# A change to a kernel

A Trainium2 kernel in raw Bass. Each change is traced through the code before it is run; then its result is given, and at the end why.

## The inputs

From the reference program:

~~~python
D_MODEL = 1024
BATCH = 1
SEQ = 512
DEPTH = 2
CHUNK = 64
EPS = 1e-6
ROPE_THETA = 10000.0
MASK_VALUE = -1e30
A_HEADS = 8
A_KV_HEADS = 2
A_HEAD_DIM = 64
A_WIDTH = A_HEADS * A_HEAD_DIM
A_KV_WIDTH = A_KV_HEADS * A_HEAD_DIM
WINDOW = 128
WINDOW_CHUNKS = WINDOW // CHUNK
B_GROUPS = 8
B_GROUP_DIM = 64
B_WIDTH = B_GROUPS * B_GROUP_DIM
B_BLOCK = 128
C_HEADS = 4
C_KEY_DIM = 128
C_VAL_DIM = 128
C_WIDTH = C_HEADS * C_KEY_DIM
N_BRANCH = 3
BRANCH_WIDTH = 512
IN_SIZES = (A_WIDTH, A_KV_WIDTH, A_KV_WIDTH, A_WIDTH,
            B_WIDTH, B_WIDTH, B_WIDTH,
            C_WIDTH, C_WIDTH, C_WIDTH, C_WIDTH,
            N_BRANCH * D_MODEL)
IN_WIDTH = sum(IN_SIZES)
SPLIT_IDX = tuple(int(i) for i in np.cumsum(IN_SIZES)[:-1])
kernel_name = "hybrid_swa_gmlp_hgrn2_block"
_drawn_inputs = setup_inputs
def setup_inputs(seed: int = 0) -> dict:
    key = jax.random.key(seed)
    ks = jax.random.split(key, 16)
    f32 = jnp.float32
    x = jax.random.normal(ks[0], (BATCH, SEQ, D_MODEL), f32)
    offsets = jax.random.randint(ks[1], (BATCH, 1), 0, 1024, dtype=jnp.int32)
    positions = (offsets + jnp.arange(SEQ, dtype=jnp.int32)[None, :]).astype(jnp.int32)
    w_in = jax.random.normal(ks[2], (DEPTH, D_MODEL, IN_WIDTH), f32) * D_MODEL ** -0.5
    b_merge = jax.random.normal(ks[3], (DEPTH, N_BRANCH, D_MODEL), f32) * 0.1
    w_branch = jax.random.normal(ks[4], (DEPTH, N_BRANCH, BRANCH_WIDTH, D_MODEL), f32) * BRANCH_WIDTH ** -0.5
    w_out = jax.random.normal(ks[5], (DEPTH, D_MODEL, D_MODEL), f32) * (0.5 * D_MODEL ** -0.5)
    norm_g = 1.0 + 0.05 * jax.random.normal(ks[6], (DEPTH, D_MODEL), f32)
    final_g = 1.0 + 0.05 * jax.random.normal(ks[7], (D_MODEL,), f32)
    attn_sinks = 0.5 * jax.random.normal(ks[8], (DEPTH, A_HEADS), f32)
    sp_w = jax.random.normal(ks[9], (DEPTH, B_GROUPS, B_BLOCK, B_BLOCK), f32) * (0.5 * B_BLOCK ** -0.5)
    sp_b = 1.0 + 0.1 * jax.random.normal(ks[10], (DEPTH, B_GROUPS, B_BLOCK), f32)
    sp_ln_g = 1.0 + 0.05 * jax.random.normal(ks[11], (DEPTH, B_WIDTH), f32)
    sp_ln_b = 0.05 * jax.random.normal(ks[12], (DEPTH, B_WIDTH), f32)
    hgrn_lb = jax.random.normal(ks[13], (DEPTH, C_WIDTH), f32)
    hgrn_norm_g = 1.0 + 0.05 * jax.random.normal(ks[14], (DEPTH, C_WIDTH), f32)
    return {"x": x, "positions": positions, "w_in": w_in, "b_merge": b_merge,
            "w_branch": w_branch, "w_out": w_out, "norm_g": norm_g, "final_g": final_g,
            "attn_sinks": attn_sinks, "sp_w": sp_w, "sp_b": sp_b, "sp_ln_g": sp_ln_g,
            "sp_ln_b": sp_ln_b, "hgrn_lb": hgrn_lb, "hgrn_norm_g": hgrn_norm_g}
def setup_inputs(seed=0):
    import zlib
    import numpy as np
    out = dict(_drawn_inputs(seed))
    spreads = {}
    factors = {'b_merge': 5.188,
     'attn_sinks': 62.35,
     'sp_b': 3.819,
     'sp_ln_g': 21.896,
     'sp_ln_b': 22.33,
     'hgrn_norm_g': 5.009}
    for name, (base, spread) in spreads.items():
        noise = np.random.default_rng([zlib.crc32(name.encode()), seed]).standard_normal(out[name].shape)
        drawn = base * np.exp(spread * noise) if base else spread * noise
        out[name] = __import__('jax').numpy.asarray(drawn.astype(out[name].dtype))
    for name, factor in factors.items():
        out[name] = (out[name] * factor).astype(out[name].dtype)
    return out
~~~

## The kernel

This version passes the check below. Parts that the changes do not touch are left out, as marked.

~~~python
from contextlib import ExitStack
import numpy as np
import concourse.bass as bass
from concourse import mybir
DEPTH, T, D = 2, 512, 1024
P = 128
KT = D // P
TB = T // P
A_HEADS, HD = 8, 64
EPS = 1e-6
ROPE_THETA = 10000.0
MASK_VALUE = -1e30
AQ, AK, AV, AG, BU, BV, BG, CQ, CF, CI, CG, MG = (
    int(v) for v in np.cumsum([0, 512, 128, 128, 512, 512, 512, 512, 512, 512, 512, 512]))
UC = 256
KB = 1024
UNITS = ([("q", 0), ("q", 1), ("k", 0), ("v", 0)]
         + [(k, p) for p in range(2) for k in ("cf", "cq", "ci")]
         + [("bv", 0), ("bv", 1), ("ag", 0), ("ag", 1), ("bu", 0), ("bu", 1)]
         + [("bg", 0), ("bg", 1), ("cg", 0), ("cg", 1)]
         + [(k, p * 3 + n) for p in range(4) for n in range(3) for k in ("merge", "mix")]
         + [("out", o) for o in range(4)])
NU = len(UNITS)
JOBS = [(u, t) for u in range(NU) for t in range(1 if UNITS[u][0] in ("k", "v") else 2)]
NJ = len(JOBS)
KIND = [UNITS[u][0] for u, _ in JOBS]
FIRST = {UNITS[u]: n for n, (u, t) in enumerate(JOBS) if t == 0}
JOBS_TO = [max(n for n, (v, _) in enumerate(JOBS) if v == u) + 1 for u in range(NU)]
BY_VECTOR = ("cf", "cq", "ag", "bu", "bg", "cg", "merge", "mix", "out")
EVAC_NO = []
# ... lines 31 to 33 left out
SG_JOBS = [n for n in range(NJ) if KIND[n] in ("ag", "bu", "bg", "cg")]
GATE_JOBS = [n for n in SG_JOBS if KIND[n] != "bu"]
BRANCH = {"ag": 0, "bg": 1, "cg": 2}
LEVELS = 7
DIAG = (12, 25)
PAIRS = ((0,), (1, 2), (3, 4), (5, 6))
ATTN = 7
LATE = {0: 2, 1: 2, 3: 4, 4: 5}
ROPE_AT = (2, 3, 3, 4, 5)
E_POOL, E_VEC, E_OUT = (3, 7), (0, 1, 2, 4, 5, 6), (0, 1, 2, 3, 4, 5, 7, 6)
NJP = 3
WB, RB = 2, 3
assert NU % WB == 0 and NU % RB == 0
def constants():
    c = np.zeros((P, P + 8 * LEVELS + 8), np.float32)
# ... lines 49 to 56 left out
    o = P + 8 * LEVELS
    freq = np.float32(ROPE_THETA) ** (-np.arange(0, HD, 2, dtype=np.float32) / np.float32(HD))
    c[:, o] = np.tile(freq, P // (HD // 2))
    c[:, o + 1] = np.where(np.arange(P) % HD < HD // 2, -2.0, 2.0)
    return c
def build(nc, x, positions, w_in, b_merge, w_branch, w_out, norm_g, final_g, attn_sinks, sp_w, sp_b,
          sp_ln_g, sp_ln_b, hgrn_lb, hgrn_norm_g, consts, out):
    f32, f32r, i32 = mybir.dt.float32, mybir.dt.float32r, mybir.dt.int32
    ALU = mybir.AluOpType
    ACT = mybir.ActivationFunctionType
    AX = mybir.AxisListType.X
    SCALE = HD ** -0.5
    NC_ = consts.shape[1]
    ctx = ExitStack()
    with ctx:
        base = [-(-nc.sbuf_base // 32) * 32]
        def region(kib):
            at = base[0]
            base[0] += int(kib * KB)
            return at
        def at(name, shape, offset, dt=f32):
            return nc.alloc_sbuf_tensor_at(name, shape, dt, offset=offset)
        XT = at("xT", [P, KT, T], region(16))
        HH = at("h_hi", [P, KT, T], r_hh := region(16), f32r)
        HL = at("h_lo", [P, KT, T], region(16), f32r)
        r_raw = region(8 * RB)
        RAW = at("w_raw", [P, RB, KT * UC], r_raw)
        WLO = at("w_lo", [P, RB, KT * UC], r_raw, f32r)
        WHI = at("w_hi", [P, WB, KT * UC], region(8 * WB), f32r)
        r_brh, r_brl = region(24), region(24)
        BRH = at("branch_hi", [P, 3, 4, T], r_brh, f32r)
        BRL = at("branch_lo", [P, 3, 4, T], r_brl, f32r)
        OX = at("branch_out", [P, 3, 4, T], r_brh)
        r_ob, r_oc3 = r_brh + 8 * KB, r_brh + 22 * KB
        SPW = at("sp_w_rows", [P, 8, P], r_ob)
        LNG = at("ln_g", [P, T], r_ob + 4 * KB)
        LNB = at("ln_b", [P, T], r_ob + 6 * KB)
        SPB = at("sp_b_rows", [P, 4, P], r_oc3)
        PR = at("probs", [P, 2, TB, P], r_brl)
        VF = at("v_a_features", [P, T], r_brl)
        VA = at("v_a", [P, TB, P], r_brl + 4 * KB)
        KP = at("k_rot", [P, T], r_brl + 6 * KB)
        BC = [at(f"decay_cum{p}", [P, 2, T], r_brl + (8 + 8 * p) * KB) for p in range(2)]
        KK = [at(f"key_c{p}", [P, 2, T], r_brl + (12 + 8 * p) * KB) for p in range(2)]
        r_scr = region(40)
        YH = at("y_hi", [P, KT, T], r_scr, f32r)
        YL = at("y_lo", [P, KT, T], r_scr + 16 * KB, f32r)
        GM = at("merge_gate", [P, 2, 2, T], r_scr + 32 * KB)
        XTOK = at("x_tokens", [P, TB, D], r_scr)
        QP = at("q_rot", [P, 4, T], r_scr)
        GV = at("gelu_v", [P, TB, T], r_scr)
        PT = at("probsT", [P, 2, T], r_scr + 8 * KB)
        WT = at("sp_wT", [P, 8, P], r_scr + 8 * KB)
        QC = [at(f"query_c{p}", [P, 2, T], r_scr + (12 + 4 * p) * KB) for p in range(2)]
        VC = at("v_c", [P, TB, T], r_scr + 20 * KB)
        XL = [at(f"level_ops{b}", [P, 2 * T], r_scr + (28 + 4 * b) * KB) for b in range(2)]
        KHT = at("k_hatT", [P, 2, 3, P], r_scr + 36 * KB)
        VB = at("v_a_even", [P, TB, P], r_scr + 36 * KB)
        E = [at(f"decay{b}", [P, 2 * T], region(4)) for b in range(2)]
        SS = at("sum_sq", [P, T], base[0] - 2 * KB)
        QS = at("q_halves_swapped", [P, 3, T], base[0] - 8 * KB)
        r_at = region(4)
        AT = at("attnT", [P, 2, T], r_at)
        R1 = at("rope_cos", [P, T], r_at)
        R2 = at("rope_sin", [P, T], r_at + 2 * KB)
        TP = at("product", [P, 2, T], r_at)
        ST = at("state", [P, 2, 3, P], region(3))
        r_sg = region(4)
        SG = at("gate", [P, 2, T], r_sg)
        QR = at("q_raw", [P, 3, T], r_sg)
        TT = at("full", [P, 2, T], r_tt := region(4))
        KS = at("k_groups_swapped", [P, T], r_tt + 2 * KB)
        CST = at("consts", [P, NC_], region(NC_ * 4 / KB))
        ONE = at("ones", [P, P], region(0.5))
        RS = at("rstd", [P, T], region(2))
        COS = at("cos", [P, T], region(2))
        SIN = at("sin", [P, T], region(2))
        base[0] = -(-base[0] // 32) * 32
        small = at("small", [P, 260], region(1040 / KB))
        assert DEPTH == 2
        assert base[0] <= nc.sbuf_usable_end, (base[0], nc.sbuf_usable_end)
        VL = small[:, 0:96].rearrange("p (l c) -> p l c", l=2)
        VC48 = small[:, 96:144]
        SK, NSK = small[:, 152:160], small[:, 160:168]
        MX, NM, SM, ES, DN, RD = (small[:, 168 + 8 * c:176 + 8 * c].rearrange("p (h t) -> p h t", h=2)
                                  for c in range(6))
        BS = small[:, 216:240].rearrange("p (b s) -> p b s", b=4)
        MV = small[:, 240:248].rearrange("p (b s) -> p b s", b=4)
        RL = small[:, 248:252]
        EP = small[:, 252:253]
        PIH = small[:, 253:254]
        RT = small[:, 254:258]
        VR = at("vec_rows", [96, P], r_brl)
        LBT = at("lb_work", [P, 64], r_brl + 1 * KB)
        POSI = at("pos_int", [P, T], r_brh, i32)
        ANG = at("angle", [P, T], r_brh + 2 * KB)
        TRN = at("turns", [P, T], r_brh + 4 * KB)
        SH = at("sin_half", [P, T], r_brh + 6 * KB)
        CH = at("cos_half", [P, T], r_brh + 8 * KB)
        OUT = at("out_tokens", [P, TB, D], r_hh)
        FGB = at("final_g_rows", [P, D], r_hh + 16 * KB)
        ID = CST[:, 0:P]
        FREQ, SIGN2 = (CST[:, P + 8 * LEVELS + c:P + 8 * LEVELS + c + 1] for c in (0, 1))
        def mask(lev):
            return CST[:, P + 8 * lev:P + 8 * (lev + 1)].bitcast(mybir.dt.uint8)
        ng = VC48[:, 0:8]
        bm = VC48[:, 8:32]
        hng, lb, oml, noml = (VC48[:, c:c + 4] for c in (32, 36, 40, 44))
        PJ = [ctx.enter_context(nc.psum_tensor(f"pj{b}", [P, T], f32)) for b in range(NJP)]
        M = [ctx.enter_context(nc.psum_tensor(f"mx{b}", [P, T], f32)) for b in range(5)]
        def sem(name):
            return ctx.enter_context(nc.semaphore(name))
        layer_sems = []
        def lsem(name):
            layer_sems.append(sem(name))
            return layer_sems[-1]
        layer_done = lsem("layer_done")
        raw_in = [lsem(f"raw_in{b}") for b in range(RB)]
        side_in = lsem("side_in")
        w_hi, w_lo, w_lo_vec = lsem("w_hi"), lsem("w_lo"), lsem("w_lo_vec")
        pj_done = lsem("pj_done")
        act_evac, vec_evac = lsem("act_evac"), lsem("vec_evac")
        norm_sum, rstd_ready = lsem("norm_sum"), lsem("rstd_ready")
        vT_done, va_ready = lsem("vT_done"), lsem("va_ready")
        clamped, vb_ready, sg_ready, gm_ready = (
            lsem(n) for n in ("clamped", "vb_ready", "sg_ready", "gm_ready"))
        vec_step, act_step, pool_step = lsem("vec_step"), lsem("act_step"), lsem("pool_step")
        vecs_ready = lsem("vecs_ready")
        rope_done, k_swapped = lsem("rope_done"), lsem("k_swapped")
        scores_done, negmax_ready, exp_done = lsem("scores_done"), lsem("negmax_ready"), lsem("exp_done")
        probs_ready, pT_done, pT_evac, pv_done = lsem("probs_ready"), lsem("pT_done"), lsem("pT_evac"), lsem("pv_done")
        oa_evac, first_zero = lsem("oa_evac"), lsem("first_zero")
        sig_ready, logf_ready = lsem("sig_ready"), lsem("logf_ready")
        c_keys = lsem("c_keys")
        diff_done, decay_ready, ops_ready = lsem("diff_done"), lsem("decay_ready"), lsem("ops_ready")
        lev_done, at_evac = lsem("lev_done"), lsem("at_evac")
        khat_ready, khT_done, khT_evac = lsem("khat_ready"), lsem("khT_done"), lsem("khT_evac")
        upd_done, state_ready, oc_done = lsem("upd_done"), lsem("state_ready"), lsem("oc_done")
        oc_evac, ocn_done, oc_rstd, oc_ready = lsem("oc_evac"), lsem("ocn_done"), lsem("oc_rstd"), lsem("oc_ready")
        wT_done, wT_evac, wT_ready = lsem("wT_done"), lsem("wT_evac"), lsem("wT_ready")
        ln_stats, ln_rstd, ln_scaled, gv_ready = lsem("ln_stats"), lsem("ln_rstd"), lsem("ln_scaled"), lsem("gv_ready")
        sv_done = lsem("sv_done")
        gated, br_hi, br_lo = lsem("gated"), lsem("br_hi"), lsem("br_lo")
        y_full, y_hi, y_lo = lsem("y_full"), lsem("y_hi"), lsem("y_lo")
        sq_ready, ss_added = lsem("sq_ready"), lsem("ss_added")
        first_num, last_num = layer_sems[0].num, layer_sems[-1].num
        assert last_num - first_num + 1 == len(layer_sems)
        layer_go, layer_seen = sem("layer_go"), sem("layer_seen")
        first_in = [sem(f"first_in{u}") for u in range(RB)]
        xg_hi, xg_lo = sem("xg_hi"), sem("xg_lo")
        first_hi, first_lo, first_lo_vec = sem("first_hi"), sem("first_lo"), sem("first_lo_vec")
        ss_ready = sem("ss_ready")
        x_in = [sem(f"x_in{j}") for j in range(KT // 2)]
        vec_in, cst_in, pos_in = sem("vec_in"), sem("cst_in"), sem("pos_in")
        fill_done, xT_done, xT_evac = sem("fill_done"), sem("xT_done"), sem("xT_evac")
        pro_step = sem("pro_step")
        p_half = sem("p_half")
        p_vec, p_act, p_sq, p_ss = sem("p_vec"), sem("p_act"), sem("p_sq"), sem("p_ss")
        vecT_done, p_diff, p_exp, p_trig, p_sin = sem("vecT_done"), sem("p_diff"), sem("p_exp"), sem("p_trig"), sem("p_sin")
        fg_in = sem("fg_in")
        e_sum, e_rstd, e_tr, e_scaled = (sem(n) for n in ("e_sum", "e_rstd", "e_tr", "e_scaled"))
        e_evac, e_evac_pool, out_sent = sem("e_evac"), sem("e_evac_pool"), sem("out_sent")
        def out_bank(n):
            return (M[0:4] + PJ + M[4:])[n]
        def bank_of(n):
            return M[n] if n < 2 else PJ[n % NJP]
        def evacuated(eng, n):
            which, value = EVAC_NO[n]
            eng.wait_ge(act_evac if which == "a" else vec_evac, value)
        def unit_load(layer, u):
            kind, i = UNITS[u]
            def w(col, n):
                return w_in[layer, :, col:col + n].rearrange("(k p) c -> p k c", p=P)
            buf = RAW[:, u % RB, :].rearrange("p (k c) -> p k c", c=UC)
            if kind == "mix":
                p, n = divmod(i, 3)
                rows = w_branch[layer, n, :, p * UC:(p + 1) * UC]
                return (buf[:, 0:4, :], rows.rearrange("(k p) c -> p k c", p=P))
            if kind == "out":
                return (buf, w_out[layer, :, i * UC:(i + 1) * UC].rearrange("(k p) c -> p k c", p=P))
            if kind in ("k", "v"):
                return (buf[:, :, 0:P], w(AK if kind == "k" else AV, P))
            if kind == "merge":
                p, n = divmod(i, 3)
                return (buf, w(MG + n * D + p * UC, UC))
            c0 = {"q": AQ, "ag": AG, "cf": CF, "cq": CQ, "ci": CI, "bv": BV, "bu": BU, "bg": BG, "cg": CG}[kind]
            return (buf, w(c0 + i * UC, UC))
        def part(buf, u, half):
            kind = UNITS[u][0]
            kn, cn = (4 if kind == "mix" else KT), (P if kind in ("k", "v") else UC)
            return buf.rearrange("p (k c) -> p k c", c=UC)[:, half * kn // 2:(half + 1) * kn // 2, 0:cn]
        def loaded(u):
            return 16 * (u // RB)
        def load_weights(eng, layer, u):
            eng.dma_start(*unit_load(layer, u)).then_inc(first_in[u], 16)
        def x_bank(k):
            return (M[2:] + PJ)[k % 6]
        block = ctx.enter_context(nc.Block())
        @block.sync
        def _(sp):
            sp.dma_start(CST[:, :], consts[:, :]).then_inc(cst_in, 16)
            for j in range(KT // 2):
                c = slice(2 * j * P, 2 * (j + 1) * P)
                sp.dma_start(XTOK[:, :, c], x[0, :, c].rearrange("(b p) d -> p b d", p=P)).then_inc(x_in[j], 16)
                if j == 1:
                    load_weights(sp, 0, 0)
            for u in range(1, RB):
                load_weights(sp, 0, u)
            sp.wait_ge(p_trig, 1)
            with sp.Fori(0, DEPTH) as layer:
                sp.wait_ge(layer_go, layer + 1)
                sp.sem_inc(layer_seen, 1)
                sp.dma_start(SPW[:, :, :], sp_w[layer].rearrange("g t s -> t g s")).then_inc(side_in, 16)
                sp.dma_start(LNG[:, :], sp_ln_g[layer].partition_broadcast(P)).then_inc(side_in, 16)
                sp.dma_start(LNB[:, :], sp_ln_b[layer].partition_broadcast(P)).then_inc(side_in, 16)
                for g in range(2):
                    sp.dma_start(SPB[g * HD:(g + 1) * HD, :, :],
                                 sp_b[layer].rearrange("(c g) t -> g c t", g=2)[g].partition_broadcast(HD))\
                      .then_inc(side_in, 16)
                sp.dma_start(SK, attn_sinks[layer].partition_broadcast(P)).then_inc(side_in, 16)
                for u in range(RB, NU):
                    sp.wait_ge(pj_done, JOBS_TO[u - RB])
                    sp.dma_start(*unit_load(layer, u)).then_inc(raw_in[u % RB], 16)
                for u in range(RB):
                    sp.wait_ge(pj_done, JOBS_TO[NU - RB + u])
                    load_weights(sp, DEPTH - 1, u)
                sp.drain().then_inc(layer_done, 1)
            sp.wait_ge(xg_lo, (DEPTH + 1) * KT)
            sp.dma_start(FGB[:, :], final_g.partition_broadcast(P)).then_inc(fg_in, 16)
            for n in E_OUT:
                half, tb = divmod(n, TB)
                c = slice(half * T, (half + 1) * T)
                if n in E_POOL:
                    sp.wait_ge(e_evac_pool, E_POOL.index(n) + 1)
                else:
                    sp.wait_ge(e_evac, E_VEC.index(n) + 1)
                sp.dma_start(out[0, tb * P:(tb + 1) * P, c], OUT[:, tb, c]).then_inc(out_sent, 16)
            sp.wait_ge(out_sent, 16 * 2 * TB)
        @block.tensor
        def _(pe):
            pe.wait_ge(cst_in, 16)
            for k in range(KT):
                if k % 2 == 0:
                    pe.wait_ge(x_in[k // 2], 16)
                if k >= 6:
                    pe.wait_ge(xT_evac, k - 5)
                for tb in range(TB):
                    last = pe.transpose(x_bank(k)[:, tb * P:(tb + 1) * P], XTOK[:, tb, k * P:(k + 1) * P], ID)
                last.then_inc(xT_done, 1)
                if k == 1:
                    pe.wait_ge(vec_in, 16 * 4)
                    pe.transpose(M[0][:, 0:80], VR[0:80, :], CST[0:80, 0:80]).then_inc(vecT_done, 1)
            pe.wait_ge(fill_done, 1)
            def operands(n):
                u, t = JOBS[n]
                kind, i = UNITS[u]
                wh = WHI[:, u % WB, :].rearrange("p (k c) -> p k c", c=UC)
                wl = WLO[:, u % RB, :].rearrange("p (k c) -> p k c", c=UC)
                if kind == "mix":
                    return bank_of(n), wh, wl, BRH[:, i % 3], BRL[:, i % 3], 4
                if kind == "out":
                    return bank_of(n), wh, wl, YH, YL, KT
                return bank_of(n), wh, wl, HH, HL, KT
            def claim(n, layer):
                u, t = JOBS[n]
                if t == 0 and u < 2:
                    pe.wait_ge(first_lo, 2 * layer + u + 1)
                    pe.wait_ge(first_lo_vec, 2 * layer + u + 1)
                elif t == 0:
                    pe.wait_ge(w_lo, u - 1)
                    pe.wait_ge(w_lo_vec, u - 1)
                if n >= NJP + 2:
                    evacuated(pe, n - NJP)
            def three(bank, wh, wl, ah, al, first, final):
                pe.matmul(bank, wh, ah, start=first, stop=False)
                pe.matmul(bank, wh, al, start=False, stop=False)
                return pe.matmul(bank, wl, ah, start=False, stop=final)
# ... lines 334 to 370 left out
            def transpose_values():
                evacuated(pe, FIRST[("v", 0)])
                for tb in range(TB):
                    last = pe.transpose(M[2][:, tb * P:(tb + 1) * P], VF[:, tb * P:(tb + 1) * P], ID)
                last.then_inc(vT_done, 1)
            def scores(j):
# ... lines 377 to 381 left out
                for tb in range(TB):
# ... lines 383 to 387 left out
                    for rows, cols, queries, held in parts:
                        for half in range(2):
                            d = slice(half * HD, (half + 1) * HD)
                            keys = KP if j // 2 == half else KS
                            last = pe.matmul(M[half][rows, cols], QP[d, j, queries], keys[d, held],
                                             start=True, stop=True)
                last.then_inc(scores_done, 1)
            def transpose_probs(j):
                pe.wait_ge(probs_ready, j + 1)
                for half in range(2):
                    for tb in range(TB):
                        last = pe.transpose(M[half][:, tb * P:(tb + 1) * P], PR[:, half, tb, :], ID)
                last.then_inc(pT_done, 1)
            def attend(j):
# ... lines 402 to 405 left out
                else:
                    pe.wait_ge(oa_evac, j)
                v = slice(j // 2 * HD, (j // 2 + 1) * HD)
                for tb in range(TB):
                    for values, q0 in ((VB, tb * P), (VA, tb * P + 64)):
                        for half in range(2):
                            o = slice(half * HD, (half + 1) * HD)
                            last = pe.matmul(M[2][o, q0:q0 + 64], values[:, tb, v], PT[:, half, q0:q0 + 64],
                                             start=True, stop=True)
                last.then_inc(pv_done, 1)
            def diagonal(p):
                evacuated(pe, FIRST[("cq", p)] + 1)
                pe.wait_ge(c_keys, p + 1)
                if p == 1:
# ... lines 420 to 448 left out
            def transpose_khat(p):
                pe.wait_ge(khat_ready, p + 1)
                pe.wait_ge(at_evac, (LEVELS + 1) * (p + 1))
                for hh in range(2):
                    for c in range(3):
                        last = pe.transpose(M[3 + hh][:, c * P:(c + 1) * P], KK[p][:, hh, c * P:(c + 1) * P], ID)
                last.then_inc(khT_done, 1)
            def state_updates(p):
                pe.wait_ge(khT_evac, p + 1)
                evacuated(pe, FIRST[("ci", p)] + 1)
                for hh in range(2):
                    h = 2 * p + hh
                    for c in range(3):
                        last = pe.matmul(M[3 + hh][:, c * P:(c + 1) * P], KHT[:, hh, c, :],
                                         VC[:, c, h * P:(h + 1) * P], start=True, stop=True)
                last.then_inc(upd_done, 1)
# ... lines 465 to 476 left out
            def head_norm(p):
                pe.wait_ge(oc_evac, p + 1)
                for hh in range(2):
                    last = pe.matmul(M[3 + hh][:, :], ONE[:, :], AT[:, hh, :], start=True, stop=True)
                last.then_inc(ocn_done, 1)
            def transpose_spatial():
                pe.wait_ge(side_in, 16 * 6)
                pe.wait_ge(pT_evac, A_HEADS // 2)
                for g in range(8):
                    last = pe.transpose(M[g // 4][:, (g % 4) * P:(g % 4 + 1) * P], SPW[:, g, :], ID)
                last.then_inc(wT_done, 1)
            def spatial(ct):
# ... lines 489 to 495 left out
                for nb in range(TB):
                    for g in range(2):
                        c = (2 * ct + g) * HD
                        last = pe.matmul(bank[g * HD:(g + 1) * HD, nb * P:(nb + 1) * P], GV[:, nb, c:c + HD],
                                         WT[:, 2 * ct + g, :], start=True, stop=True)
                last.then_inc(sv_done, 1)
# ... lines 502 to 552 left out
        def _(act):
            steps = [0]
            def chained(ins):
                steps[0] += 1
                ins.then_inc(act_step, 1)
                act.wait_ge(act_step, steps[0])
            act.dma_start(VR[0:16, :], norm_g.rearrange("l (k p) -> (l k) p", p=P)).then_inc(vec_in, 16)
            act.dma_start(VR[16:64, :], b_merge.rearrange("l n (k p) -> (l n k) p", p=P)).then_inc(vec_in, 16)
            act.dma_start(VR[64:72, :], hgrn_norm_g.rearrange("l (k p) -> (l k) p", p=P)).then_inc(vec_in, 16)
            act.dma_start(VR[72:80, :], hgrn_lb.rearrange("l (k p) -> (l k) p", p=P)).then_inc(vec_in, 16)
            def scaled_hi(k, layer):
                return act.activation(HH[:, k, :], XT[:, k, :], ACT.Copy, scale=VL[:, layer, k:k + 1])
            def split_first(u, value):
                act.wait_ge(first_in[u], value)
                for half in range(2):
                    act.activation(part(WHI[:, u, :], u, half), part(RAW[:, u, :], u, half), ACT.Copy)\
                       .then_inc(first_hi, 1)
            act.wait_ge(p_vec, 1)
            for k in range(KT):
                if k == 2:
                    split_first(0, 16)
                act.wait_ge(xT_done, k + 1)
                act.activation(XT[:, k, :], x_bank(k)[:, :], ACT.Copy).then_inc(xT_evac, 1)
                act.wait_ge(xT_evac, k + 1)
                scaled_hi(k, 0).then_inc(xg_hi, 1)
            split_first(1, 16)
            act.wait_ge(fill_done, 1)
            act.wait_ge(p_half, 1)
            act.activation(SH[:, :], ANG[:, :], ACT.Sin)
            act.activation(CH[:, :], TRN[:, :], ACT.Sin, bias=PIH, scale=-1.0).then_inc(p_sin, 1)
            act.wait_ge(p_diff, 1)
            act.activation(LBT[:, 12:20], LBT[:, 4:12], ACT.Exp).then_inc(p_exp, 1)
            def rsqrt(dst, src, scale):
                chained(act.activation(dst, src, ACT.Ln, bias=EP, scale=scale))
                return act.activation(dst, dst, ACT.Exp, scale=-0.5)
            def split_hi(u, layer):
                if u < RB:
                    act.wait_ge(first_in[u], 16 * (layer + 1))
                else:
                    act.wait_ge(raw_in[u % RB], loaded(u))
                if u >= WB:
                    act.wait_ge(pj_done, JOBS_TO[u - WB])
                for half in range(2):
                    act.activation(part(WHI[:, u % WB, :], u, half), part(RAW[:, u % RB, :], u, half), ACT.Copy)\
                       .then_inc(w_hi, 1)
            def evac(n):
                u, t = JOBS[n]
                kind, i = UNITS[u]
                src = bank_of(n)[:, :]
                done = act_evac
                if kind in BY_VECTOR:
                    return
                act.wait_ge(pj_done, n + 1)
                if kind in ("q", "k"):
                    if n >= 3:
                        act.wait_ge(rope_done, n - 2)
                    for a in range(0, P, HD):
                        b, c = a + HD // 2, a + HD
                        act.activation(QS[a:b, n % 3, :], src[b:c], ACT.Copy)
                        act.activation(QS[b:c, n % 3, :], src[a:b], ACT.Copy)
                    act.activation(QR[:, n % 3, :], src, ACT.Copy).then_inc(done, 1)
                elif kind == "v":
                    act.activation(VF[:, :], src, ACT.Copy).then_inc(done, 1)
                else:
                    if kind == "bv" and i == 0 and t == 0:
                        act.wait_ge(scores_done, A_HEADS // 2)
                    dst, fn = (VC, ACT.Copy) if kind == "ci" else (GV, ACT.Gelu_apprx_tanh)
                    for b in range(2):
                        tb = 2 * t + b
                        last = act.activation(dst[:, tb, i * UC:(i + 1) * UC], src[:, b * UC:(b + 1) * UC], fn,
                                              scale=RT[:, tb:tb + 1])
                    last.then_inc(done, 1)
            def values():
                act.wait_ge(vT_done, 1)
                for b in range(TB):
                    last = act.activation(VA[:, b, :], M[2][:, b * P:(b + 1) * P], ACT.Copy, scale=RT[:, b:b + 1])
                last.then_inc(va_ready, 1)
            def swap_keys():
                act.wait_ge(rope_done, 5)
                for a, b in ((0, HD), (HD, 0)):
                    last = act.activation(KS[a:a + HD, :], KP[b:b + HD, :], ACT.Copy)
                last.then_inc(k_swapped, 1)
            def gate(n):
                s = SG_JOBS.index(n)
                evacuated(act, n)
                fn = ACT.Gelu_apprx_tanh if KIND[n] == "bu" else ACT.Silu
                act.activation(SG[:, s % 2, :], SG[:, s % 2, :], fn).then_inc(sg_ready, 1)
            def merge_gate(n):
                u, t = JOBS[n]
                i = UNITS[u][1]
                p, b = divmod(i, 3)
                c = 8 * b + 2 * p + t
                evacuated(act, n)
                act.activation(GM[:, i % 2, t, :], GM[:, i % 2, t, :], ACT.Sigmoid, bias=bm[:, c:c + 1])\
                   .then_inc(gm_ready, 1)
            def softmax_exp(j):
                if j == 0:
                    act.wait_ge(side_in, 16 * 6)
                act.wait_ge(negmax_ready, j + 1)
                if j >= 1:
                    act.wait_ge(pT_done, j)
                for half in range(2):
                    for tb in range(TB):
                        act.activation(PR[:, half, tb, :], M[half][:, tb * P:(tb + 1) * P], ACT.Exp,
                                       bias=NM[:, half, tb:tb + 1], scale=SCALE, accum_out=SM[:, half, tb:tb + 1])
                    last = act.activation(ES[:, half, :], NM[:, half, :], ACT.Exp,
                                          bias=SK[:, 2 * j + half:2 * j + half + 1])
                last.then_inc(exp_done, 1)
            def probsT_out(j):
                act.wait_ge(pT_done, j + 1)
                if j >= 1:
                    act.wait_ge(pv_done, j)
                for half in range(2):
                    last = act.activation(PT[:, half, :], M[half][:, :], ACT.Copy)
                last.then_inc(pT_evac, 1)
            def forget(p):
                act.wait_ge(clamped, p + 1)
                act.activation(KK[p][:, :, :], BC[p][:, :, :], ACT.Sigmoid).then_inc(sig_ready, 1)
                act.wait_ge(sig_ready, p + 1)
                for hh in range(2):
                    h = 2 * p + hh
                    last = act.activation(BC[p][:, hh, :], KK[p][:, hh, :], ACT.Ln,
                                          bias=lb[:, h:h + 1], scale=oml[:, h:h + 1])
                last.then_inc(logf_ready, 1)
            def decay_exp(p, lev):
                act.wait_ge(diff_done, (LEVELS + 1) * p + lev + 1)
                act.activation(E[lev % 2][:, :], E[lev % 2][:, :], ACT.Exp).then_inc(decay_ready, 1)
            def block_exp(p):
                act.wait_ge(diff_done, (LEVELS + 1) * (p + 1))
                act.wait_ge(ops_ready, LEVELS * (p + 1))
                act.activation(E[1][:, 0:6 * P], E[1][:, 0:6 * P], ACT.Exp)
                act.activation(E[0][:, :], BC[p][:, :, :].rearrange("p h t -> p (h t)"), ACT.Exp)\
                   .then_inc(decay_ready, 1)
            def khatT_out(p):
                act.wait_ge(khT_done, p + 1)
                if p == 1:
                    act.wait_ge(upd_done, 1)
                for hh in range(2):
                    last = act.activation(KHT[:, hh, :, :], M[3 + hh][:, 0:3 * P].rearrange("p (c d) -> p c d", c=3),
                                          ACT.Copy)
                last.then_inc(khT_evac, 1)
            def recurrent_evac(p):
                act.wait_ge(oc_done, p + 1)
                for hh in range(2):
                    act.activation(OX[:, 2, 2 * p + hh, :], M[3 + hh][:, :], ACT.Copy)
                    last = act.activation(AT[:, hh, :], M[3 + hh][:, :], ACT.Square)
                last.then_inc(oc_evac, 1)
            def head_rstd(p):
                act.wait_ge(ocn_done, p + 1)
                for hh in range(2):
                    last = act.activation(AT[:, hh, :], M[3 + hh][:, :], ACT.Ln, bias=EP, scale=1.0 / P)
                chained(last)
                act.activation(AT[:, :, :], AT[:, :, :], ACT.Exp, scale=-0.5).then_inc(oc_rstd, 1)
            def spatialT_out():
                act.wait_ge(wT_done, 1)
                act.wait_ge(pv_done, A_HEADS // 2)
                for b in range(2):
                    last = act.activation(WT[:, 4 * b:4 * b + 4, :],
                                          M[b][:, :].rearrange("p (g t) -> p g t", g=4), ACT.Copy)
                last.then_inc(wT_evac, 1)
            def ln_rsqrt():
                act.wait_ge(ln_stats, 1)
                rsqrt(RL, MV[:, :, 1], 1.0).then_inc(ln_rstd, 1)
            def branch_hi(n):
                gi = GATE_JOBS.index(n)
                act.wait_ge(gated, SG_JOBS.index(n) + 1)
                kind = KIND[n]
                ct = n - FIRST[(kind, 0)]
                act.activation(BRH[:, BRANCH[kind], ct, :], TT[:, gi % 2, :], ACT.Copy).then_inc(br_hi, 1)
            def y_high(m):
                act.wait_ge(y_full, m + 1)
                act.activation(YH[:, m, :], TT[:, m % 2, :], ACT.Copy).then_inc(y_hi, 1)
            def next_x(m):
                evacuated(act, FIRST[("out", 0)] + m)
                if m >= 2:
                    act.wait_ge(ss_added, m - 1)
                act.activation(TP[:, m % 2, :], XT[:, m, :], ACT.Square).then_inc(sq_ready, 1)
                scaled_hi(m, DEPTH - 1).then_inc(xg_hi, 1)
            def token_rstd():
                act.wait_ge(norm_sum, 1)
                act.activation(RT, M[3][:, 0:TB], ACT.Ln, bias=EP, scale=1.0 / D)
                chained(act.activation(RS[:, :], M[4][:, :], ACT.Ln, bias=EP, scale=1.0 / D))
                act.activation(RT, RT, ACT.Exp, scale=-0.5)
                act.activation(RS[:, :], RS[:, :], ACT.Exp, scale=-0.5).then_inc(rstd_ready, 1)
                act.wait_ge(rstd_ready, 1)
# ... lines 738 to 786 left out
            for n in E_POOL:
                half, tb = divmod(n, TB)
                act.wait_ge(e_rstd, 1)
                act.wait_ge(e_tr, n + 1)
                act.activation(OUT[:, tb, half * T:(half + 1) * T], out_bank(n)[:, :], ACT.Copy,
                               scale=RT[:, tb:tb + 1]).then_inc(e_scaled, 1)
        @block.gpsimd
        def _(pool):
# ... lines 795 to 799 left out
            def sub(dst, full, hi):
                return pool.tensor_tensor(out=dst, in0=full, in1=hi.bitcast(f32), op=ALU.subtract)
            def split_lo(u):
                pool.wait_ge(w_hi, 2 * (u - 1) - 1)
                sub(part(WLO[:, u % RB, :], u, 0), part(RAW[:, u % RB, :], u, 0), part(WHI[:, u % WB, :], u, 0))\
                    .then_inc(w_lo, 1)
            def split_first(u, value):
                pool.wait_ge(first_hi, value)
                sub(part(WLO[:, u, :], u, 0), part(RAW[:, u, :], u, 0), part(WHI[:, u, :], u, 0))\
                    .then_inc(first_lo, 1)
# ... lines 810 to 817 left out
            def ln_affine():
                pool.wait_ge(side_in, 16 * 6)
                pool.wait_ge(ln_scaled, 1)
                pool.tensor_tensor(out=GV[:, :, :], in0=GV[:, :, :], op=ALU.mult,
                                   in1=LNG[:, :].unsqueeze(1).to_broadcast([P, TB, T])).then_inc(pool_step, 1)
                pool.wait_ge(pool_step, 1)
                pool.tensor_tensor(out=GV[:, :, :], in0=GV[:, :, :], op=ALU.add,
                                   in1=LNB[:, :].unsqueeze(1).to_broadcast([P, TB, T])).then_inc(gv_ready, 1)
            def branch_lo(n):
                gi = GATE_JOBS.index(n)
                pool.wait_ge(br_hi, gi + 1)
                kind = KIND[n]
                ct = n - FIRST[(kind, 0)]
                if kind == "bg" and ct == 0:
                    pool.wait_ge(oc_done, 1)
                if kind == "cg" and ct == 0:
                    pool.wait_ge(oc_done, 2)
                sub(BRL[:, BRANCH[kind], ct, :], TT[:, gi % 2, :], BRH[:, BRANCH[kind], ct, :]).then_inc(br_lo, 1)
            def y_low(m):
                pool.wait_ge(y_hi, m + 1)
                sub(YL[:, m, :], TT[:, m % 2, :], YH[:, m, :]).then_inc(y_lo, 1)
# ... lines 839 to 864 left out
        def _(dve):
            steps = [0]
            def chained(ins):
                steps[0] += 1
                ins.then_inc(vec_step, 1)
                dve.wait_ge(vec_step, steps[0])
            psteps = [0]
            def pchain(ins):
                psteps[0] += 1
                ins.then_inc(pro_step, 1)
                dve.wait_ge(pro_step, psteps[0])
# ... lines 876 to 903 left out
            def scaled_lo(k, layer, value):
                dve.wait_ge(xg_hi, value)
                return dve.scalar_tensor_tensor(out=HL[:, k, :], in0=XT[:, k, :], scalar=VL[:, layer, k:k + 1],
                                                in1=HH[:, k, :].bitcast(f32), op0=ALU.mult, op1=ALU.subtract)
            def split_first(u, value):
                dve.wait_ge(first_hi, value)
                dve.tensor_tensor(out=part(WLO[:, u, :], u, 1), in0=part(RAW[:, u, :], u, 1),
                                  in1=part(WHI[:, u, :], u, 1).bitcast(f32), op=ALU.subtract).then_inc(first_lo_vec, 1)
            def square_added(k):
                dve.wait_ge(p_sq, k + 1)
                if k == 0:
                    dve.tensor_copy(SS[:, :], TP[:, 0, :]).then_inc(p_ss, 1)
                    return
                dve.wait_ge(p_ss, k)
                add = dve.tensor_tensor(out=SS[:, :], in0=SS[:, :], in1=TP[:, k % 2, :], op=ALU.add)
                add.then_inc(ss_ready if k == KT - 1 else p_ss, 1)
# ... lines 920 to 946 left out
            def evac(n):
                u, t = JOBS[n]
                kind, i = UNITS[u]
                if kind not in BY_VECTOR:
                    return
                src = bank_of(n)[:, :]
                dve.wait_ge(pj_done, n + 1)
                if kind in ("cf", "cq"):
                    dst = (BC if kind == "cf" else QC)[i]
                    dve.tensor_tensor(out=dst[:, t, :], in0=src, in1=RS[:, :], op=ALU.mult).then_inc(vec_evac, 1)
                elif n in SG_JOBS:
                    s = SG_JOBS.index(n)
                    if s >= 2:
                        dve.wait_ge(gated, s - 1)
                    else:
                        dve.wait_ge(rope_done, 5)
                    dve.tensor_tensor(out=SG[:, s % 2, :], in0=src, in1=RS[:, :], op=ALU.mult).then_inc(vec_evac, 1)
                elif kind == "merge":
                    if i >= 2:
                        evacuated(dve, FIRST[("mix", i - 2)] + t)
                    dve.tensor_tensor(out=GM[:, i % 2, t, :], in0=src, in1=RS[:, :], op=ALU.mult)\
                       .then_inc(vec_evac, 1)
                elif kind == "mix":
                    p, b = divmod(i, 3)
                    dve.wait_ge(gm_ready, 2 * i + t + 1)
                    if b == 0:
                        if p == 0:
                            dve.wait_ge(br_lo, 12)
                            dve.wait_ge(oc_ready, 2)
                        else:
                            dve.wait_ge(y_lo, 2 * p)
                        dve.tensor_tensor(out=TT[:, t, :], in0=src, in1=GM[:, i % 2, t, :], op=ALU.mult)\
                           .then_inc(vec_evac, 1)
                        return
                    dve.tensor_tensor(out=TP[:, t, :], in0=src, in1=GM[:, i % 2, t, :], op=ALU.mult)\
                       .then_inc(vec_evac, 1)
                    evacuated(dve, n)
                    add = dve.tensor_tensor(out=TT[:, t, :], in0=TT[:, t, :], in1=TP[:, t, :], op=ALU.add)
                    if b == 2:
                        add.then_inc(y_full, 1)
                    else:
                        chained(add)
                else:
                    m = 2 * i + t
                    dve.tensor_tensor(out=XT[:, m, :], in0=src, in1=XT[:, m, :], op=ALU.add).then_inc(vec_evac, 1)
            def split_lo(u):
                dve.wait_ge(w_hi, 2 * (u - 1))
                dve.tensor_tensor(out=part(WLO[:, u % RB, :], u, 1), in0=part(RAW[:, u % RB, :], u, 1),
                                  in1=part(WHI[:, u % WB, :], u, 1).bitcast(f32), op=ALU.subtract).then_inc(w_lo_vec, 1)
            def rope(r):
                evacuated(dve, r)
                if r >= 1:
                    dve.wait_ge(rope_done, r)
                else:
                    dve.wait_ge(rstd_ready, 1)
                dst = QP[:, r, :] if r < 4 else KP[:, :]
                dve.tensor_tensor(out=R1[:, :], in0=QR[:, r % 3, :], in1=COS[:, :], op=ALU.mult)
                chained(dve.tensor_tensor(out=R2[:, :], in0=QS[:, r % 3, :], in1=SIN[:, :], op=ALU.mult))
                chained(dve.tensor_tensor(out=R1[:, :], in0=R1[:, :], in1=R2[:, :], op=ALU.add))
                dve.tensor_tensor(out=dst, in0=R1[:, :], in1=RS[:, :], op=ALU.mult).then_inc(rope_done, 1)
            def values_even():
                dve.wait_ge(va_ready, 1)
                dve.tensor_copy(VB[0:64, :, :], VA[0:64, :, :])
                dve.tensor_copy(VB[64:128, 1:TB, :], VA[64:128, 0:TB - 1, :]).then_inc(vb_ready, 1)
            def clamp(p):
                evacuated(dve, FIRST[("cf", p)] + 1)
                dve.tensor_scalar(BC[p][:, :, :], BC[p][:, :, :], -44.0, None, ALU.max).then_inc(clamped, 1)
            def neg_max(j):
                dve.wait_ge(scores_done, j + 1)
                for half in range(2):
                    last = dve.memset(M[half][0:64, 64:128], MASK_VALUE)
                chained(last)
                if j >= 1:
                    dve.wait_ge(negmax_ready, j)
                for half in range(2):
                    last = dve.reduce_max(MX[:, half, :], M[half][:, :].rearrange("p (b k) -> p b k", b=TB), AX)
                chained(last)
                if j >= 1:
                    dve.wait_ge(exp_done, j)
                for half in range(2):
                    last = dve.tensor_scalar(NM[:, half, :], MX[:, half, :], -SCALE,
                                             NSK[:, 2 * j + half:2 * j + half + 1], ALU.mult, ALU.min)
                last.then_inc(negmax_ready, 1)
            def normalise(j):
                dve.wait_ge(exp_done, j + 1)
                if j >= 1:
                    dve.wait_ge(probs_ready, j)
                chained(dve.tensor_tensor(out=DN, in0=SM, in1=ES, op=ALU.add))
                chained(dve.reciprocal(RD, DN))
                dve.tensor_tensor(out=PR[:, :, :, :].rearrange("p h b k -> p (h b) k"),
                                  in0=PR[:, :, :, :].rearrange("p h b k -> p (h b) k"),
                                  in1=RD.rearrange("p h t -> p (h t)").unsqueeze(2).to_broadcast([P, 2 * TB, P]),
                                  op=ALU.mult).then_inc(probs_ready, 1)
            def attn_out(j):
                dve.wait_ge(pv_done, j + 1)
                dve.tensor_copy(OX[:, 0, j, :], M[2][:, :]).then_inc(oa_evac, 1)
            def keys_and_sums(p):
                dve.wait_ge(logf_ready, p + 1)
                for hh in range(2):
                    h = 2 * p + hh
                    dve.tensor_scalar(KK[p][:, hh, :], KK[p][:, hh, :], noml[:, h:h + 1], oml[:, h:h + 1],
                                      ALU.mult, ALU.add)
                for hh in range(2):
                    for tb in range(TB):
                        b = BC[p][:, hh, tb * P:(tb + 1) * P]
                        last = dve.tensor_tensor_scan(b, ONE[:, :], b, 0.0, ALU.mult, ALU.add)
                last.then_inc(c_keys, 1)
                dve.wait_ge(c_keys, p + 1)
            def halves(a, s):
                return a.rearrange("p (b u s) -> p b u s", u=2, s=s)
# ... lines 1057 to 1069 left out
            def operands(p, lev):
# ... lines 1071 to 1079 left out
                if lev == 0:
                    evacuated(dve, FIRST[("cq", p)] + 1)
                dve.tensor_tensor(out=o[:, :, 1, :], in0=q[:, :, 1, :], in1=e[:, :, 1, :], op=ALU.mult)\
                   .then_inc(ops_ready, 1)
# ... lines 1084 to 1098 left out
            def take_level(p, lev):
                s = 64 >> lev
                dve.wait_ge(lev_done, (LEVELS + 1) * p + lev + 2)
                dve.wait_ge(at_evac, (LEVELS + 1) * p + lev + 1)
                src = M[3 + lev % 2]
                if lev == 0:
                    at5 = AT[:, :, :].rearrange("p h (c v t) -> p (h c) v t", v=2, t=P)
                    for v in range(2):
                        last = dve.tensor_copy(at5[0:64, :, v, 64:128],
                                               src[v * 64:v * 64 + 64, 0:4 * 64].rearrange("p (c t) -> p c t", t=64))
                    last.then_inc(at_evac, 1)
                    return
                nb = 32 // s
                at6 = AT[:, :, :].rearrange("p h (c v b u s) -> p (h c) v b u s", v=2, u=2, s=s, b=nb)
                for half in range(2):
# ... lines 1114 to 1116 left out
                    last = dve.copy_predicated(at6[rows, :, half, :, 1, :], msk,
                                               src[rows, 0:2 * TB * 32].rearrange("p (c b s) -> p c b s", b=nb, s=s))
                last.then_inc(at_evac, 1)
            def block_diffs(p):
                b = BC[p][:, :, :].rearrange("p h (c t) -> p h c t", t=P)
                dve.wait_ge(ops_ready, LEVELS * (p + 1) - 1)
                for hh in range(2):
                    last = dve.tensor_tensor(out=E[1][:, hh * 3 * P:(hh + 1) * 3 * P].rearrange("p (c t) -> p c t", t=P),
                                             in0=b[:, hh, 0:3, P - 1:P].to_broadcast([P, 3, P]),
                                             in1=b[:, hh, 0:3, :], op=ALU.subtract)
                last.then_inc(diff_done, 1)
            def decayed(p):
                dve.wait_ge(decay_ready, (LEVELS + 1) * (p + 1))
                dve.wait_ge(lev_done, (LEVELS + 1) * p + 1)
                dve.wait_ge(ops_ready, LEVELS * (p + 1))
                for hh in range(2):
                    dve.tensor_tensor(out=KK[p][:, hh, 0:3 * P], in0=KK[p][:, hh, 0:3 * P],
                                      in1=E[1][:, hh * 3 * P:(hh + 1) * 3 * P], op=ALU.mult)
                dve.tensor_tensor(out=QC[p][:, :, :].rearrange("p h t -> p (h t)"),
                                  in0=QC[p][:, :, :].rearrange("p h t -> p (h t)"), in1=E[0][:, :], op=ALU.mult)\
                   .then_inc(khat_ready, 1)
# ... lines 1138 to 1152 left out
            def head_scaled(p):
                dve.wait_ge(oc_rstd, p + 1)
                for hh in range(2):
                    h = 2 * p + hh
                    last = dve.scalar_tensor_tensor(out=OX[:, 2, h, :], in0=OX[:, 2, h, :], scalar=hng[:, h:h + 1],
                                                    in1=AT[:, hh, :], op0=ALU.mult, op1=ALU.mult)
                last.then_inc(oc_ready, 1)
            def spatial_mask():
                dve.wait_ge(wT_evac, 1)
                dve.memset(WT[64:128, :, 0:64], 0.0).then_inc(wT_ready, 1)
            def layer_norm_stats():
                evacuated(dve, FIRST[("bv", 1)] + 1)
                for tb in range(TB):
                    last = dve.bn_stats(BS[:, tb, :], GV[:, tb, :])
                chained(last)
                for tb in range(TB):
                    last = dve.bn_aggr(MV[:, tb, :], BS[:, tb, :])
                last.then_inc(ln_stats, 1)
            def layer_norm_scale():
                dve.wait_ge(ln_rstd, 1)
                for tb in range(TB):
                    last = dve.tensor_scalar(GV[:, tb, :], GV[:, tb, :], MV[:, tb, 0:1], RL[:, tb:tb + 1],
                                             ALU.subtract, ALU.mult)
                last.then_inc(ln_scaled, 1)
# ... lines 1177 to 1202 left out
            def next_x(m, layer):
                dve.wait_ge(sq_ready, m + 1)
                if m == 0:
                    dve.wait_ge(state_ready, 2)
                    dve.tensor_copy(SS[:, :], TP[:, 0, :]).then_inc(ss_added, 1)
                else:
                    dve.wait_ge(ss_added, m)
                    add = dve.tensor_tensor(out=SS[:, :], in0=SS[:, :], in1=TP[:, m % 2, :], op=ALU.add)
                    add.then_inc(ss_ready if m == KT - 1 else ss_added, 1)
                scaled_lo(m, DEPTH - 1, (layer + 1) * KT + m + 1).then_inc(xg_lo, 1)
            def sinks():
                dve.wait_ge(side_in, 16 * 6)
                chained(dve.tensor_scalar(NSK, SK, -1.0, None, ALU.mult))
# ... lines 1216 to 1288 left out
_INS = ["x", "positions", "w_in", "b_merge", "w_branch", "w_out", "norm_g", "final_g", "attn_sinks", "sp_w",
        "sp_b", "sp_ln_g", "sp_ln_b", "hgrn_lb", "hgrn_norm_g"]
def kernel(**inputs):
# ... lines 1292 to 1298 left out
    args = {n[3:]: nc.dram_tensor(n, a.shape, _mybir.dt.from_np(a.dtype), kind="ExternalInput").ap()
            for n, a in arrays.items()}
    o = nc.dram_tensor("out_0", (1, T, D), _mybir.dt.float32, kind="ExternalOutput").ap()
# ... lines 1302 to 1304 left out
~~~

## The check

Each version is built for the chip and then run in the instruction-level simulator with its race detector on. The run must end, and the outputs must be finite and agree with the reference within bounds. A version can fail by a data race, a semaphore race, a deadlock, NaN or inf, wrong values, a read of memory that it has not written, or a refusal by the build. The simulator fills memory that was never written with NaN and refuses most reads of bytes that still belong to an earlier tile. The race detector takes semaphore waits and drains, with what follows from them, as order. Queue order serves between TensorE's matmuls and transposes, except in the row-tile case below; on another engine it does not order a compute instruction's write after an earlier compute instruction's read, whatever the distance. It also counts as data races, when nothing orders them, two engines on one PSUM bank and 32-partition quadrant, reads included; two matmuls from different row tiles of one tiling mode into one bank and quadrant; and two Pool instructions in which different Q7 cores both read or both write the same 16 partitions, the cores being counted from each operand's start partition. A wait on an engine's compute instruction covers its earlier compute instructions. Most reads of SBUF or PSUM bytes last written under another tensor's name are refused, padding included.

## Change 1, to the kernel above

~~~diff
--- before.py
+++ after.py
@@ -183,6 +183,7 @@
         vec_step, act_step, pool_step = lsem("vec_step"), lsem("act_step"), lsem("pool_step")
         vecs_ready = lsem("vecs_ready")
         rope_done, k_swapped = lsem("rope_done"), lsem("k_swapped")
+        qs_in = lsem("qs_in")
         scores_done, negmax_ready, exp_done = lsem("scores_done"), lsem("negmax_ready"), lsem("exp_done")
         probs_ready, pT_done, pT_evac, pv_done = lsem("probs_ready"), lsem("pT_done"), lsem("pT_evac"), lsem("pv_done")
         oa_evac, first_zero = lsem("oa_evac"), lsem("first_zero")
@@ -263,6 +264,12 @@
             for u in range(1, RB):
                 load_weights(sp, 0, u)
             sp.wait_ge(p_trig, 1)
+            def swap_halves(n):
+                evacuated(sp, n)
+                for a in range(0, P, HD):
+                    b, c = a + HD // 2, a + HD
+                    sp.dma_start(QS[a:b, n % 3, :], QR[b:c, n % 3, :]).then_inc(qs_in, 16)
+                    sp.dma_start(QS[b:c, n % 3, :], QR[a:b, n % 3, :]).then_inc(qs_in, 16)
             with sp.Fori(0, DEPTH) as layer:
                 sp.wait_ge(layer_go, layer + 1)
                 sp.sem_inc(layer_seen, 1)
@@ -277,6 +284,8 @@
                 for u in range(RB, NU):
                     sp.wait_ge(pj_done, JOBS_TO[u - RB])
                     sp.dma_start(*unit_load(layer, u)).then_inc(raw_in[u % RB], 16)
+                    for n in {RB: (0, 1), RB + 1: (2, 3), RB + 2: (4,)}.get(u, ()):
+                        swap_halves(n)
                 for u in range(RB):
                     sp.wait_ge(pj_done, JOBS_TO[NU - RB + u])
                     load_weights(sp, DEPTH - 1, u)
@@ -606,10 +615,6 @@
                 if kind in ("q", "k"):
                     if n >= 3:
                         act.wait_ge(rope_done, n - 2)
-                    for a in range(0, P, HD):
-                        b, c = a + HD // 2, a + HD
-                        act.activation(QS[a:b, n % 3, :], src[b:c], ACT.Copy)
-                        act.activation(QS[b:c, n % 3, :], src[a:b], ACT.Copy)
                     act.activation(QR[:, n % 3, :], src, ACT.Copy).then_inc(done, 1)
                 elif kind == "v":
                     act.activation(VF[:, :], src, ACT.Copy).then_inc(done, 1)
@@ -999,6 +1004,7 @@
                     dve.wait_ge(rope_done, r)
                 else:
                     dve.wait_ge(rstd_ready, 1)
+                dve.wait_ge(qs_in, 64 * (r + 1))
                 dst = QP[:, r, :] if r < 4 else KP[:, :]
                 dve.tensor_tensor(out=R1[:, :], in0=QR[:, r % 3, :], in1=COS[:, :], op=ALU.mult)
                 chained(dve.tensor_tensor(out=R2[:, :], in0=QS[:, r % 3, :], in1=SIN[:, :], op=ALU.mult))
~~~

### Trace

1. Hunks in order.
- The semaphore declarations gain `qs_in = lsem("qs_in")`, a layer semaphore between `k_swapped` and `scores_done`.
- The sync program gains `swap_halves(n)`: `evacuated(sp, n)`, then four DMAs from `QR[.., n % 3, :]` to `QS[.., n % 3, :]`, each with `.then_inc(qs_in, 16)`.
- The weight loop gains calls: jobs 0 and 1 at u = 3, jobs 2 and 3 at u = 4, job 4 at u = 5.
- ACT's `evac` for q and k loses four copies out of PSUM into QS and keeps the copy into QR.
- `rope(r)` on DVE gains `dve.wait_ge(qs_in, 64 * (r + 1))`.

2. Declaration. `first_num` and `last_num` come from the ends of `layer_sems`, and the assertion demands a contiguous run. The new name is appended and numbered in one `lsem` call inside that run, so the assertion holds. Leftover increments at a layer's end would matter for the clear. Rope 4 waits for 64 * 5 = 320, and the DMAs per layer are 5 jobs x 4 x 16 = 320. Every increment is therefore consumed before DVE leaves rope 4.

3. Legality and contents of the DMAs. For a = 0: b = 32, c = 64, so QS[0:32] takes QR[32:64] and QS[32:64] takes QR[0:32]. For a = 64: b = 96, c = 128, with the same pattern. Both sides are fp32 in SBUF, 32 partitions by 512 elements (2 KiB rows), with partitions in dim 0. No transpose and no cast is asked, so the sync queue may issue them. The removed ACT copies put `src[b:c]` into `QS[a:b]`, and QR is a plain copy of `src`, so the values are the same. All 128 partitions of each slot are written under the name QS.

4. Does the DMA read QR after it is written? Job n's QR copy increments `act_evac`, and `evacuated(sp, n)` waits for that job's count. EVAC_NO's filling is among lines left out, but q and k are not in BY_VECTOR and their `done` is `act_evac`. Removing the four copies changes no increment count, since only the QR copy carried one. This read is ordered.

5. Is slot reuse safe, taking the intended meaning of `qs_in`? Job 3 reuses slot 0. ACT waits `rope_done` >= 3 - 2 = 1 before writing QR slot 0, and SP waits for `act_evac` of job 3 before writing QS slot 0. Rope 0's last instruction follows its chained read of QS, so the QS overwrite is ordered through ACT. For job 4, `rope_done` >= 2 covers rope 1. The QR overwrite against the earlier DMA's read of QR rests wholly on rope 0's wait on `qs_in` covering job 0's DMAs. That is the question of step 7.

6. Can SP's new waits close a cycle? JOBS_TO for units 0, 1 and 2 is 2, 4 and 5.
- At u = 3, SP waits `pj_done` >= 2, loads unit 3, and waits for evacuations 0 and 1; neither needs rope.
- At u = 4, it waits `pj_done` >= 4, loads unit 4, then waits for evacuation 2 and evacuation 3. Evacuation 3 needs `rope_done` 1, which needs only job 0's swap, already issued, and `rstd_ready`.
- At u = 5, it waits `pj_done` >= 5, loads unit 5, then waits for evacuation 4, which needs `rope_done` 2 and so job 1's swap, issued at u = 3.

Each printed dependence points backwards. The order of calls in the engines' main loops is left out, so full freedom from deadlock is not proved, but no cycle shows.

7. What can meet rope's waits on `qs_in`? At u = 3 SP runs:
- `evacuated(sp, 0)`, then DMAs D0 to D3 of job 0, each +16;
- `evacuated(sp, 1)`, then DMAs D4 to D7 of job 1, each +16 on the same semaphore.

Between D3 and D4 SP waits only for `act_evac` of job 1. ACT's copy of job 1 depends on `pj_done` >= 2. It does not depend on `qs_in`, on any rope, or on D0 to D3 being finished, and `pj_done` >= 2 was already required before D0. So D4 can be issued while D0 to D3 are in flight, on every schedule as far as order is enforced.

DVE's rope 0 waits `qs_in` >= 64. From the swaps at u = 3 alone, 128 can be coming from eight DMAs. The value 64 can be built of D0, D1, D2 and D4, with D3 outstanding, or of partial increments of more DMAs. The Trainium skill's DMA page states that completion is not FIFO per issuing engine, and that two DMAs in flight on one semaphore can meet a wait before the earlier has landed; it asks for one semaphore per in-flight slot. Queue order on SP therefore closes nothing.

8. Middle trip. Rope 1 waits for 128. Jobs 0 and 1 make 128, but job 2's DMAs at u = 4 need only `pj_done` >= 4 and evacuation 2, and ACT's evacuation 2 has n < 3 and no rope wait. Job 2 can thus add up to 64 before rope 1's wait is met by the proper eight. Rope 2 waits for 192, and job 3's DMAs may overlap job 2's, because evacuation 3 needs only rope 0. Rope 3 at 256 has job 4 alike, released by rope 1. Last trip: rope 4 at 320 is the total, so it alone is met unambiguously.

9. Does another wait repair step 7? Rope 0's other waits are `evacuated(dve, 0)` and `rstd_ready`, neither tied to the DMAs. `side_in` is waited at its total, 16 * 6; `raw_in` is one per buffer, with the next load gated by `pj_done`. Neither orders D0 to D3 before D4.

10. Consequence beyond the semaphore. With D3 outstanding, rope 0 reads `QS[96:128, 0, :]` while D3 may still write it, and ACT may later overwrite QR slot 0 under D3's read. These are data races, but both follow from the ambiguous count.

11. Aliases. QS lies in the first 6 KiB of the two E buffers, clear of SS in the last 2 KiB. QR shares bytes with SG, whose first writes wait `rope_done` >= 5, after rope 4's wait for the full 320. That sharing is covered.

12. Weighing. Build, operands, values and slot reuse show no fault of their own. The certain fault is `qs_in`: in the first layer rope 0's wait for 64 can be met by increments of job 1's DMAs, with nothing ordering them after job 0's. The forecast is a semaphore race at that wait; the data race on QS and QR is its consequence and ranks second. A pass would need same-queue DMAs to count as finishing in order, which the skill denies.

Verdict before the run: it fails with a semaphore race (chance of passing: 6 in 100).

### Result

The version failed with a semaphore race.

~~~text
SemaphoreRace: DVE (I-4514) waits for semaphore $125 qs_in >= 64, which can be met by SP (I-169) (incremented it to 16), SP (I-170) (incremented it to 32), SP (I-171) (incremented it to 48), SP (I-172) (incremented it to 64) and also by SP (I-174) (incremented it to 80), SP (I-175) (incremented it to 96), SP (I-176) (incremented it to 112), SP (I-177) (incremented it to 128): on hardware the wait may pass after either.
~~~

## Trying a fix

Step 7 of the trace found this fault. The message's DVE I-4514 is rope 0's wait `qs_in` >= 64; SP I-169 to I-172 are job 0's four DMAs, and I-174 to I-177 are job 1's, which raise the same semaphore to 128.

~~~diff
--- before.py
+++ after.py
@@ -184,5 +184,5 @@
         vecs_ready = lsem("vecs_ready")
         rope_done, k_swapped = lsem("rope_done"), lsem("k_swapped")
-        qs_in = lsem("qs_in")
+        qs_in = [lsem(f"qs_in{b}") for b in range(3)]
         scores_done, negmax_ready, exp_done = lsem("scores_done"), lsem("negmax_ready"), lsem("exp_done")
         probs_ready, pT_done, pT_evac, pv_done = lsem("probs_ready"), lsem("pT_done"), lsem("pT_evac"), lsem("pv_done")
@@ -269,6 +269,6 @@
                 for a in range(0, P, HD):
                     b, c = a + HD // 2, a + HD
-                    sp.dma_start(QS[a:b, n % 3, :], QR[b:c, n % 3, :]).then_inc(qs_in, 16)
-                    sp.dma_start(QS[b:c, n % 3, :], QR[a:b, n % 3, :]).then_inc(qs_in, 16)
+                    sp.dma_start(QS[a:b, n % 3, :], QR[b:c, n % 3, :]).then_inc(qs_in[n % 3], 16)
+                    sp.dma_start(QS[b:c, n % 3, :], QR[a:b, n % 3, :]).then_inc(qs_in[n % 3], 16)
             with sp.Fori(0, DEPTH) as layer:
                 sp.wait_ge(layer_go, layer + 1)
@@ -1005,5 +1005,5 @@
                 else:
                     dve.wait_ge(rstd_ready, 1)
-                dve.wait_ge(qs_in, 64 * (r + 1))
+                dve.wait_ge(qs_in[r % 3], 64 * (r // 3 + 1))
                 dst = QP[:, r, :] if r < 4 else KP[:, :]
                 dve.tensor_tensor(out=R1[:, :], in0=QR[:, r % 3, :], in1=COS[:, :], op=ALU.mult)
~~~

Each slot now counts alone. Ropes 0, 1 and 2 wait for 64; ropes 3 and 4 wait for 128 on slots 0 and 1. Job 3's increments follow rope 0 through `rope_done` >= 1 and ACT's evacuation, and job 4's follow rope 1 likewise. Two more layer semaphores stay inside the contiguous run. The left-out main loops could still hide a deadlock with SP's new waits, a moderate risk. Chance of passing: 86 in 100.

The patched version passed the check.

The run confirms that three counters, one per slot, close the race, and that no deadlock or second fault shows in the simulator; the patched version was not run on a chip. The patch cures the fault. All five swaps stay on the sync queue, and the DMAs of neighbouring jobs may still overlap, so it gives up only two more semaphores. Its three hunks depend on one another and were run together.

## Why change 1 failed

The rule stands on the Trainium skill's DMA page: completion is not FIFO per issuing engine, and each in-flight slot needs its own semaphore. Before the change, ACT's QS copies stood ahead of the QR copy that raises `act_evac`, so `evacuated(dve, r)` covered them. A chip would be exposed too: rope 0 could read stale bytes of QS. How often is not run.

The trace in hindsight. The forecast before the first run was right, and step 7 decided it. The numbers recount: 5 jobs x 4 x 16 = 320, and `JOBS_TO` is 2, 4 and 5 for units 0 to 2.

Step 11 is incomplete: QR takes 6 KiB from `r_sg`, so besides SG it covers the first 2 KiB of TT, which the step does not test. It also places QS in the bytes of E without naming what orders the swaps' writes against the uses of E. That order rests partly on left-out lines, and the passing run shows no fault there. Steps 4 and 6 lean on left-out lines, the filling of `EVAC_NO` and the call order of the main loops. The patched version, with the same calls, settles both doubts for the simulator.

Step 10's data race on QS and QR was not reported in the failing version; the patched version lacks it, since each rope now waits for its own slot's DMAs.

To carry over. When copies become DMAs that fill rotating slots, check for each wait whether the next slot's DMAs can already be in flight on the same semaphore; if they can, with nothing ordering them after the completion of the DMAs it counts, a cumulative count does not show that the earlier slot has landed. Either give each slot its own semaphore, with a slot's next DMAs ordered after the wait on its earlier ones, or order the next slot's DMAs after that wait or after the completion of the DMAs it counts.
